# A change to a kernel

A Trainium2 kernel in Tile. Each change is traced through the code before it is run; then its result is given, and at the end why.

## The inputs

From the reference program:

~~~python
D_MODEL = 1024
BATCH = 1
SEQ = 2048
DEPTH = 1
CHUNK = 64
EPS = 1e-6
GDN_HEADS = 4
GDN_DK = 128
GDN_DV = 128
GDN_CONV = 4
GDN_QK = GDN_HEADS * GDN_DK
GDN_W = GDN_HEADS * GDN_DV
MLSTM_HEADS = 4
MLSTM_DH = 64
MLSTM_CONV = 4
MLSTM_W = MLSTM_HEADS * MLSTM_DH
S5_GROUPS = 16
S5_GROUP_CH = 16
S5_STATE = 64
S5_W = S5_GROUPS * S5_GROUP_CH
D_MIX = GDN_W + MLSTM_W + S5_W
D_FF = 2816
FFN_CONV = 3
IN_SPLITS = (GDN_QK, GDN_QK, GDN_W, GDN_W, GDN_HEADS, GDN_HEADS,
             MLSTM_W, MLSTM_W, MLSTM_W, MLSTM_W, MLSTM_HEADS, MLSTM_HEADS,
             S5_W)
D_IN = sum(IN_SPLITS)
kernel_name = 'hybrid_gdn_mlstm_s5_parallel_heads'
_first_inputs = setup_inputs
_narrow_inputs = setup_inputs
~~~

The reference program's inputs, by name, type and shape:

~~~text
x: float32 [1, 2048, 1024]
norm1_w: float32 [1, 1024]
w_in: float32 [1, 1024, 3344]
gdn_conv_w: float32 [1, 4, 1536]
gdn_a_log: float32 [1, 4]
gdn_dt_bias: float32 [1, 4]
gdn_norm_w: float32 [1, 128]
mlstm_conv_w: float32 [1, 4, 512]
mlstm_i_bias: float32 [1, 4]
mlstm_f_bias: float32 [1, 4]
mlstm_norm_w: float32 [1, 64]
s5_lam_re: float32 [1, 16, 64]
s5_lam_im: float32 [1, 16, 64]
s5_log_step: float32 [1, 16, 64]
s5_b_re: float32 [1, 16, 64, 16]
s5_b_im: float32 [1, 16, 64, 16]
s5_c_re: float32 [1, 16, 16, 64]
s5_c_im: float32 [1, 16, 16, 64]
s5_d: float32 [1, 256]
s5_w_glu: float32 [1, 256, 256]
w_out: float32 [1, 1024, 1024]
norm2_w: float32 [1, 1024]
w_up: float32 [1, 1024, 5632]
ffn_conv_w: float32 [1, 3, 5632]
ffn_conv_b: float32 [1, 5632]
w_down: float32 [1, 2816, 1024]
final_norm_w: float32 [1024]
~~~

## The kernel

This version passes the check below. Parts that the changes do not touch are left out, as marked.

~~~python
from contextlib import ExitStack
import concourse.bass as bass
import concourse.tile as tile
from concourse import mybir
from concourse._compat import with_exitstack
F32 = mybir.dt.float32
F32R = mybir.dt.float32r
I32 = mybir.dt.int32
AF = mybir.ActivationFunctionType
ALU = mybir.AluOpType
AX = mybir.AxisListType
SB = bass.MemoryType.SB
# ... lines 13 to 15 left out
L = 2048
DM = 1024
KD = DM // P
BT = 512
NB = L // BT
# ... lines 21 to 43 left out
        self.wr, self.rd, self.table, self.slots = {}, {}, None, {}
# ... lines 45 to 82 left out
        for k, (end, by) in log.get(name, {}).items():
# ... lines 84 to 153 left out
class Hybrid:
    def __init__(self, ctx, tc, ins, cst, out, dbg=None):
        self.ctx, self.tc, self.nc = ctx, tc, tc.nc
# ... lines 157 to 162 left out
    def pool(self, name, side=None, space=None, ctx=None):
        kw = {}
        if side is not None:
            kw["side"] = side
        if space is not None:
            kw["space"] = space
        else:
            kw["reuse_waits"] = "tile"
        p = (ctx or self.ctx).enter_context(self.tc.tile_pool(name=name, bufs=1, **kw))
        return Pool(self.clock, p, "ps" if space == PSUM else name)
# ... lines 173 to 194 left out
    def setup(self):
# ... lines 196 to 199 left out
        self.ps = self.pool("ps", space=PSUM, ctx=self.pctx)
        self.ident = cp.tile([P, P], F32, name="ident")
        S.dma_start(out=self.ident, in_=self.cst_d[C_ID])
    def params(self):
# ... lines 204 to 257 left out
        self.gr_d = [self.dram.tile([16, P], F32, name=f"gr{b}") for b in range(NB)]
        self.cr_d = [self.dram.tile([16, P], F32, name=f"cr{b}") for b in range(NB)]
# ... lines 260 to 283 left out
    def phase_a_pools(self):
        rt = "right"
        self.rctx, self.lctx = ExitStack(), ExitStack()
        self.hp = self.pool("hp", side=rt, ctx=self.rctx)
        self.wp = self.pool("wp", side=rt, ctx=self.rctx)
        self.cv = self.pool("cv", side=rt, ctx=self.rctx)
        self.x_pool()
        self.tp = self.pool("tp", ctx=self.lctx)
        self.gp = self.pool("gp", ctx=self.lctx)
# ... lines 293 to 295 left out
        self.w_order = [c for b in range(NB) for _, _, c in self.ops_a(b)]
        self.w_raw, self.w_rdy = [], []
        self.w_next = self.w_two = 0
        self.ones = self.tp.tile([P, P], F32, name="ones")
        self.V.memset(self.ones, 1.0)
        self.halo, self.hcon, self.htmp = [self.cv.tile([P, 16, 3], F32, name=nm) for nm in ("halo", "hcon", "htmp")]
        self.htap = self.cv.tile([P, 3, 16], F32, name="htap")
        self.Sst = [self.gp.tile([P, P], F32, tag=f"S{h}", bufs=2, name="S") for h in range(H)]
        for t in self.Sst:
            self.V.memset(t, 0.0)
    def x_pool(self):
        self.xctx = ExitStack()
        self.xp = self.pool("xp", side="right", ctx=self.xctx)
    def mlstm_pool(self):
        self.mp = self.pool("mp", ctx=self.lctx)
        self.Cst = self.mp.tile([P, 2, 65], F32, name="Cst")
        self.V.memset(self.Cst, 0.0)
        self.mst = self.mp.tile([P, 4], F32, name="mst", tag="mst", bufs=2)
        self.V.memset(self.mst, 0.0)
        self.ve = self.mp.tile([P, H, 65], F32, name="ve")
        self.V.memset(self.ve[:, :, 64:65], 1.0)
        self.qz = self.mp.tile([P, 2, 2, BT], F32, name="qz")
        self.G.memset(self.qz, 0.0)
    def w_load(self):
        if self.w_next >= len(self.w_order):
            return
        c = self.w_order[self.w_next]
        self.w_next += 1
        t = self.wp.tile([P, KD, P], F32, tag="wr", bufs=2, name="wr")
        if c is None:
            self.G.memset(t, 0.0)
            for j, c0 in enumerate((2048, 3080)):
                self.S.dma_start(out=t[:, :, 8 * j:8 * j + 8],
                                 in_=self.w_in[:, c0:c0 + 8].rearrange("(k p) c -> p k c", p=P))
        else:
            self.S.dma_start(out=t, in_=self.w_in[:, c:c + P].rearrange("(k p) c -> p k c", p=P))
        self.w_raw.append(t)
    def w_split(self):
        while self.w_raw:
            yield self.w_raw[0], lambda: len(self.w_rdy) + self.w_two < 2, "wh", "wl"
            w = self.w_raw.pop(0)
            hi = self.wp.tile([P, KD, P], F32R, tag="wh", bufs=3, name="wh")
            lo = self.wp.tile([P, KD, P], F32R, tag="wl", bufs=3, name="wl")
            self.split(hi, lo, w)
            self.w_rdy.append((hi, lo))
            self.w_load()
    def x_load(self, i):
        t = i % NCB
        if t == 0:
            self.X = self.xp.tile([P, NCB, DM], F32, tag="x", bufs=1, name="xt")
        self.S.dma_start(out=self.X[:, t, :], in_=self.ins["x"][0, i * P:(i + 1) * P, :])
        self.xq.append(self.X[:, t, :])
    def square_sums(self, xt, ss, junk):
        for j in range(2):
            self.A.activation(out=junk, in_=xt[:, j * 512:(j + 1) * 512], func=AF.Square, accum_out=ss[:, j:j + 1])
    def inv_rms(self, out, ss, t):
        V = self.V
        V.tensor_tensor(out=t, in0=ss[:, :, 0], in1=ss[:, :, 1], op=ALU.add)
        V.tensor_scalar(out=t, in0=t, scalar1=1.0 / DM, scalar2=EPS, op0=ALU.mult, op1=ALU.add)
        self.rsqrt(out, t, ss[:, :, 0])
    def x_first(self):
        ss = self.xp.tile([P, NCB, 2], F32, tag="ss", bufs=2, name="ss")
        rs = self.xp.tile([P, 2, NCB], F32, tag="rs", bufs=2, name="rs")
        for t in range(NCB):
            junk = self.xp.tile([P, 512], F32, tag="junk", bufs=1, name="junk")
            self.square_sums(self.xq[t], ss[:, t, :], junk)
            if t % 2:
                self.inv_rms(rs[:, 0, t - 1:t + 1], ss[:, t - 1:t + 1, :], rs[:, 1, t - 1:t + 1])
        for t, x in enumerate(self.xq):
            r = rs[:, 0, t:t + 1]
            if t < 2:
                self.A.activation(out=x, in_=x, func=AF.Copy, scale=r)
            else:
                self.V.tensor_scalar(out=x, in0=x, scalar1=r, scalar2=None, op0=ALU.mult)
        self.xdone = 0
# ... lines 371 to 377 stand in the diff
            junk = self.xp.tile([P, 512], F32, tag="junk", bufs=1, name="junk")
            self.square_sums(self.xq[tt], ss[:, tt, :], junk)
            yield self.xq[tt], 1.0
        self.inv_rms(rs[:, 0, :], ss, rs[:, 1, :])
        for tt in range(NCB):
            yield rs, 0.5
            xt = self.xq[tt]
            self.A.activation(out=xt, in_=xt, func=AF.Copy, scale=rs[:, 0, tt:tt + 1])
        for k in range(KD):
            yield self.xq[-1], "sd", 2.0
            ps = self.ps.tile([P, NCB, P], F32, tag="sd", bufs=3, name="psx")
            for j, x in enumerate(self.xq):
                self.T.transpose(out=ps[:, j, :], in_=x[:, k * P:(k + 1) * P], identity=self.ident)
            self.A.activation(out=self.X[:, :, k * P:(k + 1) * P], in_=ps, func=AF.Copy, scale=self.n1w[k])
        self.xdone = b
    def to_channels(self, xs, k, wcol, hi, lo, psum):
        ps = self.ps.tile([P, 4, P], F32, tag=psum[0], bufs=psum[1], name="psx")
        for j, x in enumerate(xs):
            self.T.transpose(out=ps[:, j, :], in_=x[:, k * P:(k + 1) * P], identity=self.ident)
        flat = ps.rearrange("p a b -> p (a b)")
        self.A.activation(out=hi, in_=flat, func=AF.Copy, scale=wcol)
        self.V.scalar_tensor_tensor(out=lo, in0=flat, scalar=wcol, in1=f32(hi), op0=ALU.mult, op1=ALU.subtract)
    def norm1(self, n, ps, w):
        hi, lo = self.h_tiles()
        self.hT = (hi, lo)
        prod = self.proj(ps, *w)
        for k in range(KD):
            yield "sd", lambda: self.drained >= min(n - 1 + k, n)
            self.to_channels(self.xq, k, self.n1w[k], hi[k], lo[k], ("sd", self.bufs["sd"]))
            if k > 1:
# ... lines 408 to 413 stand in the diff
    def h_tiles(self):
        return ([self.hp.tile([P, BT], F32R, tag=f"hh{k}", name="hh") for k in range(KD)],
                [self.hp.tile([P, BT], F32R, tag=f"hl{k}", name="hl") for k in range(KD)])
    def norm_next(self, b, n):
        hi, lo = [], []
        self.hN = (hi, lo)
        yield lambda: self.xdone >= b
        yield self.X
        for k in range(KD):
            yield lambda: self.kdone > k
            hi.append(self.hp.tile([P, BT], F32R, tag=f"hh{k}", name="hh"))
            lo.append(self.hp.tile([P, BT], F32R, tag=f"hl{k}", name="hl"))
            v = lambda t: t.rearrange("p (j t) -> p j t", j=NCB)
            x = self.X[:, :, k * P:(k + 1) * P]
# ... lines 428 to 436 stand in the diff
        for k in range(KD):
            yield lambda: len(lo) > k
            yield lo[k]
            self.mm(ps, (wh[:, k, :], wl[:, k, :], hi[k], lo[k]), k == 0, k == KD - 1)
    def last_two(self, b, n, ops, take, follow):
        pr = []
        self.kdone = 0
        for j, (kind, i) in enumerate(ops):
            w, ps = yield from take(kind, i, n + j)
            pr.append((kind, i, ps, self.proj(ps, *w)))
            self.w_two = j
            if j == 0:
                self.add_side(self.norm_next(b + 1, n + 2), True)
        for k in range(KD):
            for p in pr:
                yield next(p[3])
            self.kdone = k + 1
        self.w_two = 0
        for kind, i, ps, g in pr:
            for _ in g:
                pass
            follow(kind, i, ps)
    def proj(self, ps, wh, wl):
        hi, lo = self.hT
        yield from self.mm3(ps, [(wh[:, k, :], wl[:, k, :], hi[k], lo[k]) for k in range(KD)])
    def post(self, steps):
        i = self.posts
        self.posts += 1
        yield lambda: self.posted >= i - 1
        yield from steps
        self.posted += 1
    def halo_sums(self):
        V = self.V
        if self.hblock == 1:
            for t in range(3):
                V.tensor_copy(out=self.htap[:, t, 0:12], in_=self.par[:, 16 + t * 12:28 + t * 12])
                V.tensor_copy(out=self.htap[:, t, 12:16], in_=self.par[:, 64 + t * 4:68 + t * 4])
        tap = lambda t, n: self.htap[:, t, :].unsqueeze(2).to_broadcast([P, 16, n])
        V.tensor_tensor(out=self.hcon, in0=self.halo, in1=tap(0, 3), op=ALU.mult)
        for t, n in ((1, 2), (2, 1)):
            V.tensor_tensor(out=self.htmp[:, :, 0:n], in0=self.halo[:, :, t:3], in1=tap(t, n), op=ALU.mult)
            V.tensor_tensor(out=self.hcon[:, :, 0:n], in0=self.hcon[:, :, 0:n], in1=self.htmp[:, :, 0:n], op=ALU.add)
    def conv4(self, b, ps, ci, taps, out):
        V, A = self.V, self.A
        yield "acc"
        if self.hblock < b:
            self.hblock = b
            self.halo_sums()
        acc = self.cv.tile([P, BT], F32, tag="acc", bufs=3, name="acc")
        A.activation(out=acc, in_=ps, func=AF.Copy, scale=taps[3])
        if b + 1 < NB:
            A.activation(out=self.halo[:, ci, :], in_=ps[:, BT - 3:BT], func=AF.Copy)
        yield acc
        for d in (1, 2, 3):
            V.scalar_tensor_tensor(out=acc[:, d:BT], in0=ps[:, 0:BT - d], scalar=taps[3 - d], in1=acc[:, d:BT],
                                   op0=ALU.mult, op1=ALU.add)
        if b:
            V.tensor_tensor(out=acc[:, 0:3], in0=acc[:, 0:3], in1=self.hcon[:, ci, :], op=ALU.add)
        self.drained += 1
        yield acc
        for o, sl in out:
            A.activation(out=o, in_=acc[sl, :], func=AF.Silu)
    def follow(self, b, kind, i, ps, st):
        A = self.A
        yield ps
        if kind in "qkv":
            t = self.tp.tile([P, BT], F32, tag="g" + kind, bufs=Q_BUFS if kind == "q" else 4, name="g" + kind)
            ci = 4 * "qkv".index(kind) + i
            yield from self.conv4(b, ps, ci, self.gcw[ci], [(t, slice(0, P))])
            st["tiles"][i].append(t)
            return
        if kind == "mq":
            yield from self.conv4(b, ps, 12 + i, self.mcw[i], [(self.qz[0:64, i, 0, :], slice(0, 64)),
                                                            (self.qz[64:128, i, 1, :], slice(64, 128))])
            return
        if kind == "mk":
            yield from self.conv4(b, ps, 14 + i, self.mcw[2 + i], [(st["mk"][:, i, :], slice(0, P))])
            return
        if kind in "gu":
            yield "acc"
            t = self.cv.tile([P, BT], F32, tag="acc", bufs=3, name="gu")
        if kind == "g":
            A.activation(out=t, in_=ps, func=AF.Copy)
            self.add_side(self.gates(b, t, st), True)
        elif kind == "u":
            us = t.rearrange("p (t n) -> p t n", t=8)
            A.activation(out=us, in_=ps.rearrange("p (n t) -> p t n", t=8), func=AF.Copy)
        elif kind == "z":
            t = self.tp.tile([P, BT], F32, tag="gz", bufs=Z_BUFS, name="gz")
            A.activation(out=t, in_=ps, func=AF.Silu)
            st["z"][i].append(t)
        elif kind == "mv":
            A.activation(out=st["mv"][:, i, :], in_=ps, func=AF.Copy)
        else:
            A.activation(out=st["mo"][:, i, :], in_=ps, func=AF.Sigmoid)
            if i == 1:
                self.ml_live.append(Side(self.mlstm(b, st["mk"], st["mv"], st["mo"], st)))
        self.drained += 1
        if kind == "g":
            yield lambda: "s" in st
        elif kind == "u":
            yield t
            self.S.dma_start(out=self.u_d[i * P:(i + 1) * P, :, b * 64:(b + 1) * 64], in_=us)
            if b == NB // 2 - 1 and i == 1:
                self.add_side(self.s5_part([(self.s5_run, (0, 128, 1))]))
            if b == NB - 1 and i == 1:
                self.xctx.close()
                self.add_side(self.s5_part([(self.s5_run, (128, 128, 4)), (self.s5_glu, ())]))
    @staticmethod
    def ops_a(b):
        qkv = [[(n, h, 512 * j + h * P) for j, n in enumerate("qkv")] for h in range(H)]
        z = [[("z", h, 1536 + h * P)] for h in range(H)]
        m = [(n, j, 2056 + 256 * i + j * P) for i, n in enumerate(("mq", "mk", "mv", "mo")) for j in range(2)]
        ops = [("g", 0, None), ("u", 0, 3088), ("u", 1, 3216)]
        unit = {"m": m}
        for h in range(H):
            unit.update({"0123"[h]: qkv[h], "abcd"[h]: z[h]})
        return sum((unit[c] for c in ORDER[b]), ops)
    def main_a(self):
        self.posts = self.posted = self.drained = self.hblock = n = 0
        for b in range(NB):
            st = {"tiles": [[] for _ in range(H)], "z": [[] for _ in range(H)]}
            def take(kind, i, n):
                if kind == "q":
                    yield lambda: len(self.gdn_live) < 4
# ... lines 562 to 568 stand in the diff
                yield lambda: self.w_rdy
                w = self.w_rdy.pop(0)
                if n == 0:
                    yield lambda: self.xdone >= b
                    yield tuple(self.xq)
                tag = f"b{n % 3}"
                yield w[1], tag, lambda: self.drained >= n - 2
                return w, self.ps.tile([P, BT], F32, tag=tag, bufs=1, name="ps" + kind)
            def follow(kind, i, ps):
                self.add_side(self.post(self.follow(b, kind, i, ps, st)))
                if kind == "v":
                    self.gdn_live.append(Side(self.gdn(b, i, st["tiles"][i], st["z"][i], st)))
            ops = [op[:2] for op in self.ops_a(b)]
            last = ops[-2:] if b < NB - 1 else []
            for kind, i in ops[:len(ops) - len(last)]:
                w, ps = yield from take(kind, i, n)
                if kind == "g":
                    yield from self.norm1(n, ps, w) if b == 0 else self.proj_next(ps, *w)
                else:
                    yield from self.proj(ps, *w)
                n += 1
                follow(kind, i, ps)
            if last:
                yield from self.last_two(b, n, last, take, follow)
                n += 2
    def decay(self):
        w = [self.const.tile([P, 4], F32, name=f"sw{i}") for i in range(3)]
        wi = self.const.tile([P, 4], I32, name="swi")
        self.exp(self.na, self.al, w[0], w[1], w[2], wi)
        self.V.tensor_scalar(out=self.na, in0=self.na, scalar1=-1.0, scalar2=None, op0=ALU.mult)
    def gates(self, b, gs, gt):
        V, A, S, T = self.V, self.A, self.S, self.T
        gp = self.tp
        yield gs, "sd"
        pt = self.ps.tile([P, NCB, P], F32, tag="sd", bufs=3, name="pt")
        for c in range(NCB):
            T.transpose(out=pt[:, c, :], in_=gs[:, c * P:(c + 1) * P], identity=self.ident)
        gt["s"] = True
        shp = [P, NCB, 16]
        tl = lambda nm, dt=F32, bufs=1, s=shp: gp.tile(s, dt, tag="G" + nm, bufs=bufs, name="G" + nm)
        y, ay, e, n, r, q, ii = tl("y"), tl("ay"), tl("e"), tl("n"), tl("r"), tl("q"), tl("ii", I32)
        bc = lambda a: a.unsqueeze(1).to_broadcast(shp)
        V.tensor_tensor(out=y, in0=pt[:, :, 0:16], in1=bc(self.gb), op=ALU.add)
        V.tensor_tensor(out=y, in0=y, in1=bc(self.sg), op=ALU.mult)
        V.scalar_tensor_tensor(out=ay, in0=y, scalar=-1.0, in1=y, op0=ALU.mult, op1=ALU.min)
        self.exp(e, ay, n, r, q, ii)
        if b == 0:
            self.decay()
        yield e
        V.tensor_scalar(out=n, in0=e, scalar1=2.0, scalar2=None, op0=ALU.add)
        V.reciprocal(out=n, in_=n)
        V.tensor_tensor(out=n, in0=n, in1=e, op=ALU.mult)
        V.tensor_tensor(out=r, in0=n, in1=n, op=ALU.mult)
        V.tensor_scalar(out=q, in0=r, scalar1=2.0 / 17, scalar2=None, op0=ALU.mult)
        for c in (15, 13, 11, 9, 7, 5, 3):
            V.scalar_tensor_tensor(out=q, in0=q, scalar=2.0 / c, in1=r, op0=ALU.add, op1=ALU.mult)
        V.scalar_tensor_tensor(out=q, in0=q, scalar=2.0, in1=n, op0=ALU.add, op1=ALU.mult)
        yield q
        V.scalar_tensor_tensor(out=q, in0=y, scalar=0.0, in1=q, op0=ALU.max, op1=ALU.add)
        beta = tl("beta", bufs=2, s=[P, H, NCB])
        yb = y[:, :, 0:4].rearrange("p c h -> p h c")
        eb = e[:, :, 0:4].rearrange("p c h -> p h c")
        t0 = tl("t0", s=[P, H, NCB])
        V.tensor_scalar(out=t0, in0=yb, scalar1=0.0, scalar2=None, op0=ALU.is_ge)
        V.scalar_tensor_tensor(out=beta, in0=eb, scalar=-1.0, in1=t0, op0=ALU.add, op1=ALU.mult)
        V.tensor_scalar(out=t0, in0=eb, scalar1=1.0, scalar2=None, op0=ALU.add)
        V.reciprocal(out=t0, in_=t0)
        V.scalar_tensor_tensor(out=beta, in0=beta, scalar=1.0, in1=t0, op0=ALU.add, op1=ALU.mult)
        gf = tl("gf", s=[P, 32])
        V.tensor_tensor(out=gf[:, 0:16].rearrange("p (h c) -> p h c", c=NCB),
                        in0=q[:, :, 4:8].rearrange("p c h -> p h c"),
                        in1=self.na.unsqueeze(2).to_broadcast([P, H, NCB]), op=ALU.mult)
        V.tensor_scalar(out=gf[:, 16:32].rearrange("p (c h) -> p c h", h=H), in0=q[:, :, 12:16],
                        scalar1=-1.0, scalar2=None, op0=ALU.mult)
# ... lines 643 to 677 left out
    def gdn(self, b, h, tiles, gz, gt):
# ... lines 679 to 688 left out
        side = lambda nm: self.ps.tile(sh, F32, tag="sd", bufs=3, name="sd_" + nm)
        hside = lambda nm: side(nm).rearrange("p c t -> p (c t)")[:, 0:256].rearrange("p (c t) -> p c t", c=NCB)
# ... lines 691 to 698 left out
        pk = side("k")
# ... lines 700 to 719 left out
        pq = side("q")
# ... lines 721 to 729 left out
        gk = side("gk")
# ... lines 731 to 748 left out
        gq = side("gq")
# ... lines 750 to 761 left out
        pv = side("v")
# ... lines 763 to 769 left out
        pt = side("pt")
# ... lines 771 to 774 left out
        for lev in range(1, NM):
# ... lines 776 to 795 left out
            pt = side("pt")
# ... lines 797 to 806 left out
        p1 = side("p1")
# ... lines 808 to 834 left out
        po = side("o")
# ... lines 836 to 853 left out
        pt = side("py")
# ... lines 855 to 861 left out
    def mlstm(self, b, kT, vT, og, gt):
# ... lines 863 to 972 left out
        self.ml_busy = False
        self.ml_done += 1
    def s5_setup(self, pool):
# ... lines 976 to 1102 left out
        S.dma_start(out=self.toep_d, in_=zero.unsqueeze(1).to_broadcast([P, NG, P]))
        x2 = tl("x2", s3)
        NQ = 4
        for q0 in range(0, NG, NQ):
            sl = slice(q0, q0 + NQ)
            bq = lambda x: x[:, sl].unsqueeze(2).to_broadcast([P, NQ, 16])
            qt = lambda nm, n: pool.tile([P, NQ, n, 16], F32, tag="t_" + nm, bufs=2, name="t_" + nm)
            CA, IT = qt("CA", 9), qt("IT", 8)
            yield {"V": LEAD, "G": LEAD}
            for k in range(9):
                todo = [(V, CA[:, :, k, :], C1, C2, x1)]
                if k < 8:
                    todo.append((G, IT[:, :, 7 - k, :], BB1, BB2, x2))
                for e, o, p1, p2, xx in todo:
                    e.tensor_tensor(out=o, in0=p1[:, sl], in1=bq(Ar[:, :, k]), op=M)
                    e.tensor_tensor(out=xx[:, sl], in0=p2[:, sl], in1=bq(Ai[:, :, k]), op=M)
                    e.tensor_tensor(out=o, in0=o, in1=xx[:, sl], op=AD)
                if k % 4 == 3:
                    yield {"V": LEAD, "G": LEAD}
            for g0 in range(0, NQ, 4):
                yield IT, CA, "sd"
                pi = self.ps.tile([P, 4, P], F32, tag="sd", bufs=3, name="pi")
                pk = self.ps.tile([P, 4, P], F32, tag="sd", bufs=3, name="pk")
                for g in range(g0, g0 + 4):
                    T.transpose(out=pi[:, g - g0, :], in_=IT[:, g].rearrange("p t h -> p (t h)"), identity=self.ident)
                for g in range(g0, g0 + 4):
                    T.matmul(out=pk[0:16, g - g0, :], lhsT=BB1[:, q0 + g, :],
                             rhs=CA[:, g, 0:8, :].rearrange("p m j -> p (m j)"), start=True, stop=True)
                A.activation(out=IT[:, g0:g0 + 4].rearrange("p g t h -> p g (t h)"), in_=pi, func=AF.Copy)
                KT = ctk("t_KT")
                A.activation(out=KT[0:16], in_=pk[0:16], func=AF.Copy)
                yield KT
                for t in range(8):
                    S.dma_start(out=self.toep_d[16 * t:16 * t + 16, q0 + g0:q0 + g0 + 4, 16 * t:P],
                                in_=KT[0:16, :, 0:P - 16 * t])
            S.dma_start(out=self.inj_d[:, sl, :], in_=IT.rearrange("p g t h -> p g (t h)"))
            S.dma_start(out=self.ca_d[:, sl, :], in_=CA[:, :, 1:9, :].rearrange("p g m j -> p g (m j)"))
        tt(self.r8, er, er, M)
        tt(self.r8, self.r8, self.r8, M)
        tt(self.r8, self.r8, self.r8, M)
        c0, s0 = cs, si
        for k in range(3):
            tt(a, c0, c0, M)
            tt(b_, s0, s0, M)
            tt(z, c0, s0, M)
            tt(self.c8, a, b_, SB)
            ts(self.s8, z, 2.0, M)
            c0, s0 = self.c8, self.s8
        ts(self.s8[64:128], self.s8[64:128], -1.0, M)
        rot = bcr.rearrange("p (g i e n) -> p g i e n", g=NG, i=2, e=2)
        base = [self.c8, self.s8]
        for i in range(2):
            C, Sn = rot[:, :, i, 0, :], rot[:, :, i, 1, :]
            V.memset(C[:, :, 0], 1.0)
            V.memset(Sn[:, :, 0], 0.0)
            V.tensor_copy(out=C[:, :, 1], in_=base[0])
            V.tensor_copy(out=Sn[:, :, 1], in_=base[1])
            k = 2
            while k <= 16:
                h = k // 2
                cm, sm = (a, b_) if k < 16 else (cr, ci)
                tt(cm, C[:, :, h], C[:, :, h], M)
                tt(z, Sn[:, :, h], Sn[:, :, h], M)
                tt(cm, cm, z, SB)
                tt(sm, C[:, :, h], Sn[:, :, h], M)
                ts(sm, sm, 2.0, M)
                if k < 16:
                    bk = lambda x: x.unsqueeze(2).to_broadcast([P, NG, k])
                    for o, a1, a2, op in ((C, cm, sm, SB), (Sn, sm, cm, AD)):
                        tt(x1[:, :, 0:k], C[:, :, 0:k], bk(a1), M)
                        tt(x2[:, :, 0:k], Sn[:, :, 0:k], bk(a2), M)
                        tt(o[:, :, k:2 * k], x1[:, :, 0:k], x2[:, :, 0:k], op)
                k *= 2
            base = [cr, ci]
# ... lines 1177 to 1189 stand in the diff
        more = n0 + N < L // 8
        W = N + 1 if more else N
        NI = -(-W // 16)
        tl = lambda nm, b=1, w=N: ep.tile([P, QG, w], F32, tag="e_" + nm, bufs=b, name="e_" + nm)
        chunks = lambda d, g: d[16 * g:16 * g + 16, :, n0:n0 + N].rearrange("h t n -> t h n")
        def table(nm, b, w, d, g0):
            t = tl(nm, b, w)
            S.dma_start(out=t, in_=d[:, g0:g0 + QG, :])
            return t
        def load(g0):
            U = tl("U", 2)
            for g in range(QG):
                S.dma_start(out=U[:, g, :], in_=chunks(self.u_d, g0 + g))
            return U, table("inj", 2, P, self.inj_d, g0), table("rot", 1, 64, self.rot_d, g0)
        yield 1.0
        nxt = load(0)
        for g0 in range(0, 16, QG):
            U, inj, rot = nxt
            toep, ca = table("toep", 1, P, self.toep_d, g0), table("ca", 1, P, self.ca_d, g0)
            yield rot, "e_X"
            Cr, Sr, x1, x2, Z, X = [tl(nm, 1, NI * 16) for nm in ("Cr", "Sr", "x1", "x2", "Z", "X")]
            i0 = n0 // 16
            sq = [P, NI, 16]
            for g in range(QG):
                v = lambda t: t[:, g, :].rearrange("p (i j) -> p i j", j=16)
                hi = [rot[:, g, 32 + 16 * e + i0:32 + 16 * e + i0 + NI].unsqueeze(2).to_broadcast(sq)
                      for e in range(2)]
                lo = [rot[:, g, 16 * e:16 + 16 * e].unsqueeze(1).to_broadcast(sq) for e in range(2)]
                for e, o, a1, a2, t1, t2, op in ((V, Cr, 0, 1, x1, x2, SB), (G, Sr, 1, 0, Z, X, AD)):
                    e.tensor_tensor(out=v(t1), in0=hi[0], in1=lo[a1], op=M)
                    e.tensor_tensor(out=v(t2), in0=hi[1], in1=lo[a2], op=M)
                    e.tensor_tensor(out=v(o), in0=v(t1), in1=v(t2), op=op)
            yield Cr, Sr, U, inj, "sd"
            if g0 + QG < 16:
                nxt = load(g0 + QG)
            pi = self.ps.tile([P, QG, N], F32, tag="sd", bufs=3, name="pi")
            for g in range(QG):
                T.matmul(out=pi[:, g, :], lhsT=inj[:, g, :], rhs=U[:, g, :], start=True, stop=True)
            sw = x2
            A.activation(out=sw[0:64, :, 0:N], in_=pi[64:128], func=AF.Copy)
            A.activation(out=sw[64:128, :, 0:N], in_=pi[0:64], func=AF.Copy)
            V.tensor_copy(out=Z[:, :, 0], in_=self.s5c[:, g0:g0 + QG])
            V.tensor_tensor(out=Z[:, :, 1:W], in0=pi[:, :, 0:W - 1], in1=Cr[:, :, 1:W], op=M)
            yield sw
            V.tensor_tensor(out=x1[:, :, 1:W], in0=sw[:, :, 0:W - 1], in1=Sr[:, :, 1:W], op=M)
            V.tensor_tensor(out=Z[:, :, 1:W], in0=Z[:, :, 1:W], in1=x1[:, :, 1:W], op=AD)
            for g in range(QG):
                V.tensor_tensor_scan(out=X[:, g, 0:W], data0=self.r8[:, g0 + g:g0 + g + 1].to_broadcast([P, W]),
                                     data1=Z[:, g, 0:W], initial=0.0, op0=M, op1=AD)
            if more:
                V.tensor_copy(out=self.s5c[:, g0:g0 + QG], in_=X[:, :, N])
            yield X
            Xn, Zn, xn = X[:, :, 0:N], Z[:, :, 0:N], x1[:, :, 0:N]
            A.activation(out=xn[0:64], in_=Xn[64:128], func=AF.Copy)
            A.activation(out=xn[64:128], in_=Xn[0:64], func=AF.Copy)
            V.tensor_tensor(out=Zn, in0=Xn, in1=Cr[:, :, 0:N], op=M)
            yield x1
            V.tensor_tensor(out=xn, in0=xn, in1=Sr[:, :, 0:N], op=M)
            V.tensor_tensor(out=Zn, in0=Zn, in1=xn, op=SB)
            yield Z, toep, ca, "sd"
            py = self.ps.tile([P, QG, N], F32, tag="sd", bufs=3, name="py")
            for g in range(QG):
                T.matmul(out=py[:, g, :], lhsT=toep[:, g, :], rhs=U[:, g, :], start=True, stop=False)
                T.matmul(out=py[:, g, :], lhsT=ca[:, g, :], rhs=Z[:, g, 0:N], start=False, stop=True)
            A.activation(out=Xn, in_=py, func=AF.Copy)
            yield X
            for g in range(QG):
                S.dma_start(out=chunks(self.ys_d, g0 + g), in_=X[:, g, 0:N])
    def s5_glu(self, ep):
        V, A, T, S = self.V, self.A, self.T, self.S
        NH = 128
        wg = ep.tile([P, 2, 256], F32, name="wg")
        S.dma_start(out=wg, in_=self.ins["s5_w_glu"][0].rearrange("(k p) c -> p k c", p=P))
        yield wg
# ... lines 1264 to 1294 left out
    def s5_part(self, parts):
        yield lambda: self.s5_ready and not self.s5_busy
        self.s5_busy = True
        for part, args in parts:
            c = ExitStack()
            yield from part(self.pool("s5e", ctx=c), *args)
            c.close()
# ... lines 1302 to 1339 left out
    def mixed(self):
        return self.y_done == NB * H and self.ml_done == NB and len(self.wout) == KD
    def ffn_pools(self):
        self.wctx.close()
        self.lctx.close()
        self.pctx.close()
        self.ps = self.pool("ps2", space=PSUM)
        self.bufs = {"big": 5, "sd": 3, "y": 1, "yh": 2, "yl": 2}
        self.bq = self.operands(self.pool("kp", ctx=self.rctx), 5)
        self.fw = self.pool("fw", ctx=self.rctx)
        self.op = self.pool("op", ctx=self.octx)
        self.ffn_plan()
        self.add_side(self.first_build())
    def out_proj(self):
# ... lines 1354 to 1367 left out
        def x_ahead():
            for i in range(n):
# ... lines 1370 to 1372 left out
                else:
                    if self.early < 0:
                        self.early = i
                        self.add_side(again(i))
# ... lines 1377 to 1380 left out
        def after(i, x, late, junk):
# ... lines 1382 to 1386 left out
            if late and i < n - 1:
# ... lines 1388 to 1391 left out
                yield from self.norm2(i, x, rs[:, 0:1])
            free.add(i)
        def again(e):
# ... lines 1395 to 1398 left out
            for i in range(e):
# ... lines 1400 to 1402 left out
                yield from self.norm2(i, x, rs[:, 0, i:i + 1])
        self.normed = set()
        self.add_side(y_ahead())
        self.add_side(x_ahead())
        for i in range(n):
# ... lines 1408 to 1413 left out
            x, late = yield from self.out_prod(xs, y)
            self.add_side(after(i, x, late, y[1].rearrange("p k t -> p (k t)")[:, 0:512]))
# ... lines 1416 to 1464 left out
    def first_build(self):
        yield lambda: all(i in self.normed for i in range(HALF // P))
        yield from self.build(0, lambda: self.op.tile([P, BT], F32, tag="n_b", bufs=4, name="n_b"))
# ... lines 1468 to 1511 left out
    def raw_load(self):
# ... lines 1513 to 1519 left out
        elif kind == "U":
# ... lines 1521 to 1530 left out
    def make(self):
# ... lines 1532 to 1553 left out
        elif j == 4:
# ... lines 1555 to 1572 left out
    def up_pair(self, hf, i):
# ... lines 1574 to 1577 left out
        def prod(o):
            ps = yield from self.bank()
# ... lines 1580 to 1582 left out
            yield from self.mm3(ps, [(hi[:, k, :], lo[:, k, :], bh[:, k, :], bl[:, k, :]) for k in range(4)])
# ... lines 1584 to 1618 left out
        ps = yield from prod(0)
# ... lines 1620 to 1622 left out
        ps = yield from prod(1)
# ... lines 1624 to 1626 left out
        ps = yield from prod(2)
# ... lines 1628 to 1630 left out
        ps = yield from prod(3)
# ... lines 1632 to 1635 left out
        ps = yield from prod(4)
# ... lines 1637 to 1641 left out
        ps = yield from prod(5)
# ... lines 1643 to 1646 left out
        ps = yield from prod(6)
# ... lines 1648 to 1651 left out
    def down(self, blk, dn, more):
# ... lines 1653 to 1700 left out
        for gi, ms in enumerate(groups):
# ... lines 1702 to 1708 left out
            for t in range(NT):
                tt = slice(t * P, (t + 1) * P)
                for c in range(2):
# ... lines 1712 to 1720 left out
                    if gi == len(groups) - 1:
# ... lines 1722 to 1724 left out
                        if c:
                            self.add_side(final(t))
# ... lines 1727 to 1734 left out
    def ffn(self):
        S = self.S
        self.fq = self.pool("fq", ctx=self.rctx)
# ... lines 1738 to 1743 left out
        for hf in range(NH):
            with ExitStack() as c:
                self.fu = self.pool("fu", side="right", ctx=c)
                while len(self.parts) < NPART - 1:
                    self.make()
                if hf == 0:
                    self.rest = False
                    self.add_side(self.rest_build(lambda: self.fu.tile([P, BT], F32, tag="f_cv", bufs=5, name="f_cv")))
                else:
                    yield lambda: self.built
                for i in range(MF):
                    if hf == 0 and i == 2:
                        self.add_side(self.last_norm())
                    yield from self.up_pair(hf, i)
                yield lambda: len(self.normed) == L // P
                for _, f in sorted(self.later, key=lambda x: x[0]):
                    f()
                self.later, self.fu = [], None
            with ExitStack() as c:
                dn = self.pool("dn", side="right", ctx=c)
                for nm, n, dt in (("x", 3, F32), ("h", 4, F32R), ("l", 4, F32R)):
                    dn.tile([P, BT], dt, tag="d_" + nm, bufs=n, name="d_" + nm)
                self.raw_mids = [], {}
                self.next_load = self.next_split = self.done_split = 0
                if hf + 1 < NH:
                    self.built = False
                    self.add_side(self.build(hf + 1, lambda: dn.tile([P, BT], F32, tag="d_a", bufs=8, name="d_b")))
                for q in range(NQ):
                    yield from self.down(hf * NQ + q, dn, q + 1 < NQ)
                yield lambda: not any(sd.gen.__name__ == "final" for sd in self.misc)
    def add_side(self, gen, first=False):
        self.misc.insert(0 if first else len(self.misc), Side(gen))
    def active(self):
        return self.misc + self.gdn_live[:3] + self.ml_live
    def ready(self, sd, now):
        t = 0.0
        for n in sd.needs:
            if callable(n):
                if not n():
                    return None
            elif isinstance(n, str):
                t = max(t, self.clock.slot(n, self.bufs[n]))
            elif isinstance(n, dict):
                t = max([t] + [self.clock.free[e] - v for e, v in n.items()])
            elif isinstance(n, float):
                t = max(t, sd.at + n)
            else:
                t = max(t, self.clock.written(n))
        return t
    def step(self, sd):
        self.cur = sd
        try:
            y = next(sd.gen)
        except StopIteration:
            for q in (self.gdn_live, self.ml_live, self.misc):
                if sd in q:
                    q.remove(sd)
            return False
        sd.needs = y if isinstance(y, tuple) else (y,)
        sd.at = max(self.now, self.clock.free["T"])
        return True
    def drive(self, main=None, cond=lambda: True):
        main = Side(main) if main else None
        while main or (self.active() and cond()):
            now = self.now = max(self.now, self.clock.free["T"])
            best, at = None, None
            for sd in self.active() + ([main] if main else []):
                r = self.ready(sd, now)
                if r is not None and (best is None or r < at):
                    best, at = sd, r
                    if r <= now:
                        break
            assert best, "nothing can go on"
            self.now = max(now, at)
            if not self.step(best) and best is main:
                return
    def finish_sides(self, cond=lambda: True):
        self.drive(None, cond)
    def run(self):
        self.now = 0.0
        self.bufs = {"b0": 1, "b1": 1, "b2": 1, "sd": 3, "sq0": 1, "sq1": 1, "e_X": 1, "acc": 3, "wh": 3, "wl": 3,
                     "y": 1, "yh": 2, "yl": 2}
        self.misc, self.gdn_live, self.ml_live = [], [], []
        self.inv_done = self.e_done = self.y_done = 0
        self.seq_done = [0, 0]
        self.ml_busy = self.s5_busy = self.s5_ready = False
        self.wout = []
        self.ml_done = self.glu_done = self.n_out = 0
        self.xq, self.xdone = [], -1
# ... lines 1833 to 1839 stand in the diff
        self.rctx.close()
        self.finish_sides(lambda: self.glu_done < 2 or self.s5_busy)
        self.rctx, c, self.wctx, self.octx = [ExitStack() for _ in range(4)]
        wo = self.pool("wo", side="right", ctx=c)
        self.oe = self.pool("oe", side="right", ctx=c)
        self.add_side(self.w_out_load(wo, self.pool("ws", side="right", ctx=self.wctx)))
        self.drive(self.out_proj())
        self.finish_sides()
        self.octx.close()
        c.close()
        self.bufs = {"big": 5, "sd": 3}
        self.drive(self.ffn())
        self.finish_sides()
@with_exitstack
def kernel_body(ctx: ExitStack, tc: tile.TileContext, *aps, dbg=None):
    names = _INS
    ins = dict(zip(names, aps[:len(names)]))
    cst, out = aps[len(names)], aps[len(names) + 1]
    k = Hybrid(ctx, tc, ins, cst, out, dbg)
    with tc.manual_schedule():
        k.run()
        if dbg:
            dbg(k)
        k.rctx.close()
_INS = ['x', 'norm1_w', 'w_in', 'gdn_conv_w', 'gdn_a_log', 'gdn_dt_bias', 'gdn_norm_w',
        'mlstm_conv_w', 'mlstm_i_bias', 'mlstm_f_bias', 'mlstm_norm_w',
        's5_lam_re', 's5_lam_im', 's5_log_step', 's5_b_re', 's5_b_im', 's5_c_re', 's5_c_im',
        's5_d', 's5_w_glu', 'w_out', 'norm2_w', 'w_up', 'ffn_conv_w', 'ffn_conv_b', 'w_down',
        'final_norm_w']
_OUTS = [((1, 2048, 1024), 'float32')]
def _constants():
    import numpy as np
    s, t = np.meshgrid(np.arange(P), np.arange(P), indexing="ij")
    c = np.zeros((C_N, P, P), np.float32)
    c[C_ID] = s == t
    c[C_TRI] = s <= t
    c[C_CAPT] = np.where(s <= t, 0.0, CAP)
    c[C_CAPD] = np.where(s > t, 0.0, CAP)
    c[C_MASK] = (s // 2 == t // 2) & (s > t)
    for i in range(1, NM):
        w = 1 << i
        up = [j for j in range(P) if (j // w) % 2 == 1]
        m = (s // (2 * w) == t // (2 * w)) & ((s // w) % 2 == 0)
        k = (i - 1) * 64
        c[C_UP + k // P, :, k % P:k % P + 64] = m[:, up]
    return c
def kernel(**inputs):
    import numpy as _np
    import concourse.bacc as _bacc
    import concourse.tile as _tile
    from concourse import mybir as _mybir
    from concourse.bass_utils import run_bass_kernel_spmd as _run
    nc = _bacc.Bacc("TRN2", target_bir_lowering=False, num_devices=1)
    arrays, args = {}, []
    for name in _INS + ["const"]:
        a = _constants() if name == "const" else _np.ascontiguousarray(inputs[name])
        arrays[f"in_{name}_dram"] = a
        args.append(nc.dram_tensor(f"in_{name}_dram", a.shape, _mybir.dt.from_np(a.dtype), kind="ExternalInput").ap())
    for i, (shape, dtype) in enumerate(_OUTS):
        dt = _mybir.dt.from_np(_np.dtype(dtype))
        args.append(nc.dram_tensor(f"out_{i}_dram", shape, dt, kind="ExternalOutput").ap())
    with _tile.TileContext(nc) as tc:
        kernel_body(tc, *args)
    r = _run(nc, [arrays], core_ids=[0])
    got = tuple(r.results[0][f"out_{i}_dram"] for i in range(len(_OUTS)))
    return got[0]
~~~

## The check

Each version is built for the chip and then run in the instruction-level simulator with its race detector on. The run must end, and the outputs must be finite and agree with the reference within bounds. A version can fail by a data race, a semaphore race, a deadlock, NaN or inf, wrong values, a read of memory that it has not written, or a refusal by the build. The simulator fills memory that was never written with NaN and refuses most reads of bytes that still belong to an earlier tile. Tile gives a tile its slot at its first write; tiles of one tag take their slots in the order in which the code first writes them, while other ready work may be reordered; a deadlock over slots is found when the kernel is built. The race detector takes semaphore waits and drains, with what follows from them, as order. Queue order serves between TensorE's matmuls and transposes, except in the row-tile case below; on another engine it does not order a compute instruction's write after an earlier compute instruction's read, whatever the distance. It also counts as data races, when nothing orders them, two engines on one PSUM bank and 32-partition quadrant, reads included; two matmuls from different row tiles of one tiling mode into one bank and quadrant; and two Pool instructions in which different Q7 cores both read or both write the same 16 partitions, the cores being counted from each operand's start partition. A wait on an engine's compute instruction covers its earlier compute instructions. Most reads of SBUF or PSUM bytes last written under another tensor's name are refused, padding included.

## Change 1, to the kernel above

~~~diff
--- before.py
+++ after.py
@@ -371,7 +371,7 @@
     def x_prep(self, b):
         for tt in range(NCB):
             self.x_load(b * NCB + tt)
-            yield 5.0 if b > 1 else 0.0
+            yield 5.0
         ss = self.xp.tile([P, NCB, 2], F32, tag="ss", bufs=2, name="ss")
         rs = self.xp.tile([P, 2, NCB], F32, tag="rs", bufs=2, name="rs")
         for tt in range(NCB):
@@ -408,6 +408,7 @@
                 yield lo[k - 2]
                 next(prod)
         self.xq = []
+        self.add_side(self.s5_first())
         self.add_side(self.x_prep(1))
         self.add_side(self.ffn_params())
         yield from prod
@@ -428,9 +429,7 @@
             self.A.activation(out=v(hi[k]), in_=x, func=AF.Copy)
             (self.V if k % 3 == 2 else self.G).tensor_tensor(out=v(lo[k]), in0=x, in1=f32(v(hi[k])), op=ALU.subtract)
         self.xq = []
-        if b == 1:
-            self.add_side(self.s5_first())
-        elif b < NB - 1:
+        if b < NB - 1:
             self.add_side(self.x_prep(b + 1))
     def proj_next(self, ps, wh, wl):
         hi, lo = self.hT = self.hN
@@ -562,7 +561,7 @@
                 if kind in "qz":
                     yield lambda: self.y_done > b * H + i - (Q_BUFS if kind == "q" else Z_BUFS)
                 if kind == "mq" and i == 0:
-                    yield lambda: not self.ml_busy
+                    yield lambda: self.s5_ready and not self.ml_busy
                     self.ml_busy = True
                     for nm in ("mk", "mv", "mo"):
                         st[nm] = self.mp.tile([P, 2, BT], F32, tag=nm, name=nm)
@@ -1177,13 +1176,11 @@
             yield {"V": LEAD}
         S.dma_start(out=self.rot_d, in_=rot.rearrange("p g i e n -> p g (i e n)"))
     def s5_first(self):
-        self.xctx.close()
         c = ExitStack()
-        yield from self.s5_setup(self.pool("s5s", side="right", ctx=c))
+        yield from self.s5_setup(self.pool("s5s", ctx=c))
         c.close()
+        self.mlstm_pool()
         self.s5_ready = True
-        self.x_pool()
-        yield from self.x_prep(2)
     def s5_run(self, ep, n0, N, QG):
         V, A, G, T, S = self.V, self.A, self.G, self.T, self.S
         M, AD, SB = ALU.mult, ALU.add, ALU.subtract
@@ -1833,7 +1830,6 @@
         self.setup()
         self.phase_a_pools()
         self.params()
-        self.mlstm_pool()
         self.add_side(self.w_split())
         self.drive(self.main_a())
         self.finish_sides(lambda: self.posted < self.posts)
~~~

### Trace

1. The hunks in diff order.
 - `x_prep`: the pause after each load is 5.0 for every block; it was 0.0 for block 1. Tag `x` (bufs 1), S DMAs.
 - `norm1`: `s5_first` is queued as a side ahead of `x_prep(1)` and `ffn_params`.
 - `norm_next`: the `b == 1` branch is gone; `x_prep(b + 1)` is queued for b = 1 and 2.
 - `take`: the first `mq` also needs `s5_ready`.
 - `s5_first`: `xctx` is neither closed nor reopened, pool `s5s` goes to the default side, `mlstm_pool()` runs after its close, and `x_prep(2)` is gone.
 - `run`: the early `mlstm_pool()` is gone.

2. Does the pause alter data? A float need is handled by `t = max(t, sd.at + n)`, host scheduling only. The loads stay `self.X[:, t, :]` for t = 0..3, rows (4b+t)*128. It emits no instruction.

3. Does every block still get its x? Block 0: `x_first` sets `self.xdone = 0`. Block 1: `norm1` empties `xq` after all eight `to_channels` calls and queues `x_prep(1)`. `last_two` at b = 0 starts `norm_next(1)`, which waits for `xdone >= 1`. At its end 1 < 3 queues `x_prep(2)`. At b = 1 `norm_next(2)` queues `x_prep(3)` (2 < 3). At b = 2 `norm_next(3)` queues none. That makes blocks 1, 2 and 3, once each. Were the old branch kept with the new `norm1` line, the setup would run twice; it is gone.

4. Can `x_prep(2)` overwrite an X still in use? The tag has one buffer, and `x_load` at t = 0 asks for a new tile. The last readers of the old X, eight A activations and eight V or G subtractions, were emitted by `norm_next` before `self.xq = []`. The DMA therefore waits for readers that stand earlier in the trace and need nothing from that DMA. For block 1 the last readers are the 32 transposes of `norm1`, also emitted. Tile makes the write wait for them, so there is neither a race nor a cycle.

5. Who still opens and closes `xp`? `phase_a_pools` calls `x_pool()`, and `follow` closes `xctx` at `b == NB - 1 and i == 1` of kind `u`. That post runs in block 3, after `proj_next` has started on hN. Must every read of X have been emitted by then? The printed lines of `proj_next` need `len(lo) > k` up to k = 7. The `g` projection of block 3 precedes both `u` operations, so all eight slices have been read. On the right side the printed stack is hp, wp, cv, xp, so xp is on top at the close. One close matches one open.

6. Pool order on the left. At the first step of `s5_first` the printed stack is tp, gp, then `s5s` in its own ExitStack. The body of `s5_setup` finishes, `c.close()` pops `s5s`, and `mlstm_pool()` puts mp on `lctx`. Later `s5_part` opens `s5e` only after `self.s5_ready`, which is set after mp exists; so `s5e` lies above mp and is popped first. `lctx.close()` pops mp, gp, tp. Whether `ffn_params` opens a pool of its own is in left-out lines. The printed pools nest.

7. Is any mp tile used before it exists? Names: `Cst`, `mst`, `ve`, `qz`, and the tags `mk`, `mv`, `mo`. `st["mk"]` and its fellows are allocated after `yield lambda: self.s5_ready and not self.ml_busy`. In the m list `mq` 0 comes first, so `qz` is written by `conv4` only later, and the `mlstm` side starts only at `mo` 1. The left-out part of `gates` is not visible; its printed SBUF tiles come from tp. `G.memset(self.qz, 0.0)` precedes the SiLU writes in the trace, and Tile orders that cross-engine write pair, so the zero halves are intact.

8. mp now takes bytes freed by `s5s`. Are the pending DMA reads of `rot`, IT and CA covered? Pools are made with `reuse_waits` set to "tile", and the memsets that first write `Cst`, `mst`, the last column of `ve` and `qz` write whole new tiles or slices under new names. The later `ve` columns are written in left-out `mlstm` lines. Semaphores for reuse are Tile's, so the old readers are waited for.

9. Can the driver stall at `mq`? Main is held until `s5_ready`. The printed needs of `s5_setup` are `{"V": LEAD}`, `{"V": LEAD, "G": LEAD}`, tiles already written, and slots of `sd`. None names a counter that main advances. `active()` returns all of misc, so `s5_first` remains eligible. The `sd` tiles pi and pk are allocated and filled between two yields, pi by transposes and then pk by matmuls, so slot order equals first-write order and two of three slots suffice. Other users, `gates` and `gdn`, do not wait on mq in printed lines. The old pattern could not block main here, but the new one has no return path to it. The sides of block 0 can go on too: `post` waits only for earlier posts.

10. Is `s5_ready` reached before S5 use? `s5_part` at b = 1 waits for it. Main cannot pass `mq` of block 0 otherwise, so it is already true. `u_d` writes do not depend on it.

11. PSUM and DRAM. `sd` tiles are 4*128*4 = 2048 bytes, one bank; tags b0..b2 are untouched. In block 0 the setup's A copies of pi and pk follow T writes through Tile's dependencies, and live tiles have separate banks. `toep_d` is zeroed and then overlaid through the same handle in an unchanged order. No new operand shape or engine appears.

12. Space. Before, `s5s` took the place of xp (x 16384 + junk 2048 + about 128 bytes) while mp was live. Now `s5s` lies beside xp without mp. Printed mp parts are qz 8192, mk/mv/mo 3*4096 = 12288, ve 1040, Cst 520: about 22 KB, plus left-out temporaries. Printed `s5s` parts are CA 2*2304, IT 2*2048, rot 4096, and KT at 2048 a buffer, plus the rest left out. The requirement is that `s5s` not exceed mp plus whatever slack and later `s5e` room there is. The total cannot be formed; the visible sizes suggest a fit, not a proof.

13. Weighing. Data order, counts and names close. The riskiest new access is the mp memsets over former `s5s` bytes and the `qz` use behind them, closed by the `s5_ready` wait and by `mlstm_pool()` standing before `self.s5_ready = True`. What remains is space with `s5s` and `xp` together, or a hidden pool in `ffn_params`; neither follows from printed lines. The version is expected to pass, with main idling longer in block 0.

Verdict before the run: it passes the check (chance of passing: 77 in 100).

### Result

The version deadlocked.

~~~text
DeadlockException: Deadlock detected!
Tile wh_2901 (needed by I-2903, InstActivation from kernel.py::141) is waiting for a slot of tag 'wh' (without tag= or offset=, a tile's tag is its name) of pool 'wp' (bufs=3); all of that tag's slots are held by wh_2704, wh_2763, wh_2894.
Tile wr_2905 (needed by I-2906, InstDMACopy from kernel.py::141) is waiting for a slot of tag 'wr' (without tag= or offset=, a tile's tag is its name) of pool 'wp' (bufs=2); all of that tag's slots are held by wr_2767, wr_2898.
If the tiles on a line above must be live at the same time, raise bufs= for their tag or give some of them another tag.
  line 1897, in kernel: with _tile.TileContext(nc) as tc:
~~~

## Trying a fix

The message: wh_2901 finds its three slots held by wh_2704, wh_2763 and wh_2894; wr_2905 finds wr_2767 and wr_2898. Only last_two keeps two popped pairs whose matmuls are not yet emitted. take pops the second pair and yields while w_two is still 0, since `self.w_two = j` runs after it. With w_rdy empty, w_split may then make two pairs, wh_2894 and wh_2901: 2 + 2 = 4 tiles for 3 slots. Activation I-2903 waits for matmuls that need norm_next's later activations; wr_2905 waits for that split. Moving s5_first into block 0 and pausing x_prep(1) likely delayed the splits until that gap. The second hold must count before its take. A fourth buffer would only add space; no other printed place holds two pairs.

~~~diff
--- before.py
+++ after.py
@@ -442,7 +442,7 @@
         self.kdone = 0
         for j, (kind, i) in enumerate(ops):
+            self.w_two = j
             w, ps = yield from take(kind, i, n + j)
             pr.append((kind, i, ps, self.proj(ps, *w)))
-            self.w_two = j
             if j == 0:
                 self.add_side(self.norm_next(b + 1, n + 2), True)
~~~

During the second take w_two is 1, so w_split adds a pair only when w_rdy is empty. Two ready pairs made earlier become one at the pop, so at most two popped plus one ready fill three slots. An empty w_rdy still permits one split, so take cannot starve. No bytes are added. Remaining risks are s5s beside xp, left-out lines of s5_setup or ffn_params, and another order that the host schedule now brings out. Chance of passing: 77 in 100.

The patched version passed the check.

The run confirms that moving the assignment removes the deadlock, with no second fault behind it; the patched version was not run on a chip. It does not show which edit opened the window. It cures the fault and keeps the change, giving up splits made ahead during the second `take`. "need norm_next's later activations" is false: `proj` reads `self.hT`, which `norm_next` does not write; those matmuls are emitted after the waiting write. "would only add space" undersells `bufs=4`, which also fits the count.

## Why change 1 failed

The rule that decides the case is that a tag has `bufs` slots, and a tile written while all are held waits for a release. If that release needs instructions that the engine order fixed by `tc.manual_schedule()` places behind the waiting write, the build stops. The rule comes from the message and from the check's account of slots.

The kernel above has the late assignment too. No wait or counter protected it there; since it passed, its clock-driven choice of sides evidently left the window unused. Which edit opened the window was not isolated.

On a chip. The build stops while the instructions are being ordered, so no program exists and nothing reaches a chip.

The trace in hindsight. Step 9 stopped short. It asked only whether the driver can stall at `mq`, and the only slots that it counted were those of `sd`; `w_split`, the side that fills `wh` and `wl` and loads `wr`, was visited by no step. Step 2 prepared the miss with "host scheduling only": `drive` picks the next generator by `ready`, so a changed pause or a new early side changes the order in which tiles are first written, and so which of them are held together.

The byte sums of step 12 recount correctly, and the patched version passed with pool nesting, x loads and S5 order unchanged. Step 13 was wrong to leave only space or a hidden pool as open risks: the slots of `wh`, `wl` and `wr` had not been checked.

To carry over. When a change moves pauses or side work in a driver that emits instructions by estimated time, check each slot-guarding counter at every yield between the pop of a tile and the update of the counter. Count held, ready and about-to-be-written tiles against bufs.
